# A change to a kernel

A Trainium2 kernel in Tile for eight cores. Each change is traced through the code before it is run; then its result is given, and at the end why.

## The inputs

From the reference program:

~~~python
D_MODEL = 1024
BATCH = 1
SEQ = 1024
DEPTH = 1
N_Q_HEADS = 8
N_KV_HEADS = 2
HEAD_DIM = 64
Q_GROUP = N_Q_HEADS // N_KV_HEADS
ATT_WIDTH = N_Q_HEADS * HEAD_DIM
KV_WIDTH = N_KV_HEADS * HEAD_DIM
WINDOW = 128
ATT_BLOCK = 128
SGU_WIDTH = D_MODEL // 2
SGU_GROUPS = 8
SGU_GROUP_DIM = SGU_WIDTH // SGU_GROUPS
SGU_CHUNK = 128
N_BRANCHES = 2
IN_WIDTH = ATT_WIDTH + 2 * KV_WIDTH + 2 * SGU_WIDTH + N_BRANCHES * D_MODEL
D_FF = 256 * ((8 * D_MODEL // 3 + 255) // 256)
CONV_WIDTH = 3
NORM_EPS = 1e-6
NEG_INF = -1e30
kernel_name = "hybrid_gated_swa_sgu_convffn"
_drawn_inputs = setup_float32
def setup_float32(seed: int = 0) -> dict:
    key = jax.random.key(0)
    ks = jax.random.split(key, 20)
    f32 = jnp.float32
    def nrm(k, shape, scale):
        return jax.random.normal(k, shape, f32) * scale
    return {
        "x": nrm(ks[0], (BATCH, SEQ, D_MODEL), 1.0),
        "mix_norm": 1.0 + nrm(ks[1], (DEPTH, D_MODEL), 0.05),
        "w_in": nrm(ks[2], (DEPTH, D_MODEL, IN_WIDTH), D_MODEL ** -0.5),
        "q_norm": 1.0 + nrm(ks[3], (DEPTH, HEAD_DIM), 0.05),
        "k_norm": 1.0 + nrm(ks[4], (DEPTH, HEAD_DIM), 0.05),
        "sinks": nrm(ks[5], (DEPTH, N_Q_HEADS), 0.5),
        "sgu_norm": 1.0 + nrm(ks[6], (DEPTH, SGU_WIDTH), 0.05),
        "w_s": nrm(ks[7], (DEPTH, SGU_GROUPS, SGU_CHUNK, SGU_CHUNK), SGU_CHUNK ** -0.5),
        "b_s": 1.0 + nrm(ks[8], (DEPTH, SGU_GROUPS, SGU_CHUNK), 0.1),
        "w_oa": nrm(ks[9], (DEPTH, ATT_WIDTH, D_MODEL), ATT_WIDTH ** -0.5),
        "w_ob": nrm(ks[10], (DEPTH, SGU_WIDTH, D_MODEL), SGU_WIDTH ** -0.5),
        "w_out": nrm(ks[11], (DEPTH, D_MODEL, D_MODEL), D_MODEL ** -0.5),
        "ffn_norm": 1.0 + nrm(ks[12], (DEPTH, D_MODEL), 0.05),
        "w_up": nrm(ks[13], (DEPTH, D_MODEL, 2 * D_FF), D_MODEL ** -0.5),
        "conv_w": nrm(ks[14], (DEPTH, CONV_WIDTH, 2 * D_FF), CONV_WIDTH ** -0.5),
        "conv_b": nrm(ks[15], (DEPTH, 2 * D_FF), 0.02),
        "w_down": nrm(ks[16], (DEPTH, D_FF, D_MODEL), D_FF ** -0.5),
    }
def setup_float32(seed=0):
    import zlib
    import numpy as np
    out = dict(_drawn_inputs(seed))
    spreads = {}
    factors = {'q_norm': 7.881, 'k_norm': 8.0, 'sinks': 200.0, 'sgu_norm': 4.398, 'conv_b': 4.12}
    for name, (base, spread) in spreads.items():
        noise = np.random.default_rng([zlib.crc32(name.encode()), seed]).standard_normal(out[name].shape)
        drawn = base * np.exp(spread * noise) if base else spread * noise
        out[name] = __import__('jax').numpy.asarray(drawn.astype(out[name].dtype))
    for name, factor in factors.items():
        out[name] = (out[name] * factor).astype(out[name].dtype)
    return out
def setup_inputs():
    return {k: jnp.asarray(v).astype(jnp.bfloat16) for k, v in setup_float32(0).items()}
~~~

## The kernel

This version passes the check below.

~~~python
import numpy as np
import ml_dtypes
from concourse import bass, mybir
from concourse.kernels.custom_comms.operand import get_peer_info
from concourse.libnrt import ArmIdentity
G = [list(range(8))]
ARMS = [ArmIdentity(k, n=128) for k in range(128)]
PA = {a.logical: a.pa for a in ARMS}
BF = mybir.dt.bfloat16
F32 = mybir.dt.float32
A = mybir.AluOpType
AF = mybir.ActivationFunctionType
AX = mybir.AxisListType
NFF = 11
LIM = 4
FLIM = 4
CH = [(0, 256), (256, 512), (512, 768), (768, 1024)]
def bc(ap, dim, n):
    shape = list(ap.shape)
    shape[dim] = n
    return ap.broadcast_to(shape)
def input_shard_spec():
    return {"x": (None, ("core_a", "core_b"), None)}
def _consts():
    bf = ml_dtypes.bfloat16
    i = np.arange(128)
    m_own = (i[:, None] <= i[None, :]).astype(np.float32)
    big = np.concatenate([m_own, 1.0 - m_own], 1)
    slopes = 2.0 ** -(np.arange(8) + 1.0)
    feat = np.zeros((8, 128, 22))
    for c in range(8):
        for b in range(2):
            for h in range(4):
                s = slopes[c % 2 * 4 + h]
                feat[c, :, (b * 4 + h) * 2] = -s * (b * 128 + i)
                feat[c, :, (b * 4 + h) * 2 + 1] = s
        for b in range(3):
            feat[c, :, 16 + b * 2] = 1.0
            feat[c, :, 17 + b * 2] = -1e30 if c < 2 and b == 0 else i + (b - 1) * 128.0
    mask = (i[None, :] <= i[:, None]).astype(np.int32)
    return big.astype(bf), feat.reshape(1024, 22).astype(bf), mask
def kernel(tc, ins, outs):
    nc = tc.nc
    out = outs[0]
    big_h, feat_h, mask_h = _consts()
    big_d = nc.inline_tensor(big_h, name="c_big")
    feat_d = nc.inline_tensor(feat_h, name="c_feat")
    mask_d = nc.inline_tensor(mask_h, name="c_mask")
    x = ins["x"][0]
    w_in = ins["w_in"][0].rearrange("(a p) f -> p a f", p=128)
    w_oa = ins["w_oa"][0].rearrange("(a p) f -> p a f", p=128)
    w_ob = ins["w_ob"][0].rearrange("(a p) f -> p a f", p=128)
    w_o = ins["w_out"][0].rearrange("(a p) f -> p a f", p=128)
    w_up = ins["w_up"][0].rearrange("(a p) f -> p a f", p=128)
    w_dn = ins["w_down"][0].rearrange("(a p) f -> p a f", p=128)
    phalf = nc.tensor.partition_id() % 2
    pother = (phalf + 1) % 2
    vhalf = nc.vector.partition_id() % 2
    vother = (vhalf + 1) % 2
    E = mybir.EngineType
    SYNC = mybir.DependencyInfo(mybir.DependencyClass.Sync, mybir.DependencyReason.SCHED_ONLY)
    with tc.sbuf_pool(name="sb", bufs=1) as sb, tc.sbuf_pool(name="wp", bufs=21) as wp, \
            tc.psum_pool(name="ps", bufs=8) as ps:
        def bank(dt=F32, n=512):
            return ps.tile([128, n], dt, name="bank", tag="bank")
        loads = []
        def ld(out, in_, lim=LIM):
            i = nc.sync.dma_start(out=out, in_=in_)
            if len(loads) >= lim:
                tc.add_manual_dep(i.ins, loads[-lim].ins.name, SYNC, reason="bounded queue")
            loads.append(i)
        def wtile(shape):
            return wp.tile(shape, BF, name="wchunk", tag="wchunk")
        def ld_cols(src, off, dyn=None):
            t = wtile([128, 8, 256])
            sl = bass.ds(dyn + off, 256) if dyn is not None else slice(off, off + 256)
            for k in range(2):
                ld(t[:, k * 4:(k + 1) * 4, :], src[:, k * 4:(k + 1) * 4, sl])
            return t
        wz = sb.tile([128, 512], BF, name="wz")
        nc.vector.memset(wz[:], 0.0)
        xs = [sb.tile([128, 1024], BF, name=f"x{b}") for b in range(2)]
        xs.insert(0, None)
        win = {}
        big = sb.tile([128, 256], BF, name="big")
        ident = sb.tile([128, 128], BF, name="ident")
        ld(xs[1][:], x[0:128, :])
        prm0 = sb.tile([8, 128], BF, name="prm0")
        nc.sync.dma_start(out=prm0[:], in_=ins["mix_norm"][0].rearrange("(a f) -> a f", f=128))
        ld(xs[2][:], x[128:256, :])
        m_own = big[:, 0:128]
        m_prev = big[:, 128:256]
        win["kv"] = ld_cols(w_in, 512)
        pid = nc.sync.partition_id()
        half = pid % 2
        other = (half + 1) % 2
        prm1 = sb.tile([8, 128], BF, name="prm1")
        prm = sb.tile([NFF, 8, 128], BF, name="prm")
        nc.gpsimd.memset(ident[:], 0.0)
        nc.gpsimd.affine_select(out=ident[:], in_=ident[:], compare_op=A.not_equal, fill=1.0, base=0,
                                pattern=[[-1, 128]], channel_multiplier=1)
        gqk = sb.tile([64, 2], BF, name="gqk")
        mask = sb.tile([128, 128], mybir.dt.int32, name="mask")
        cw = ins["conv_w"][0].rearrange("t (v h i f) -> (t v) h i f", v=2, h=2, f=128)
        cb = ins["conv_b"][0].rearrange("(v h i f) -> v h i f", v=2, h=2, f=128)
        win["q"] = ld_cols(w_in, 0, half * 256)
        feat = sb.tile([128, 22], BF, name="feat")
        nc.sync.dma_start(out=feat[:], in_=feat_d[bass.ds(pid * 128, 128), :])
        snk = sb.tile([128, 4], BF, name="snk")
        nc.sync.dma_start(out=snk[:], in_=bc(ins["sinks"][:, bass.ds(half * 4, 4)], 0, 128))
        win["sv"] = ld_cols(w_in, 1280, half * 256)
        win["su"] = ld_cols(w_in, 768, half * 256)
        win["g", 0, 0] = ld_cols(w_in, 1792, half * 512)
        nc.sync.dma_start(out=big[:], in_=big_d[:, :])
        nc.sync.dma_start(out=mask[:], in_=mask_d[:, :])
        wsr = sb.tile([128, 4, 128], BF, name="wsr")
        ld(wsr[:], ins["w_s"][0][bass.ds(half * 4, 4)].rearrange("g i j -> i g j"))
        sgg = sb.tile([128, 256], BF, name="sgg")
        nc.sync.dma_start(out=sgg[:], in_=bc(ins["sgu_norm"][:, bass.ds(half * 256, 256)], 0, 128))
        bsb = sb.tile([128, 2, 128], BF, name="bsb")
        for par in range(2):
            nc.sync.dma_start(out=bsb[par * 64:(par + 1) * 64], in_=bc(ins["b_s"][0].rearrange("(h t c) i -> h c t i", h=2, c=2)[bass.ds(half, 1), par], 0, 64))
        for s, c in ((0, 1), (1, 0), (1, 1)):
            win["g", s, c] = ld_cols(w_in, 1792 + s * 1024 + c * 256, half * 512)
        wab = []
        for src in (w_oa, w_ob):
            t = wtile([128, 4, 512])
            for k, hs in enumerate((half, other)):
                ld(t[:, k * 2:k * 2 + 2, :], src[:, bass.ds(hs * 2, 2), bass.ds(half * 512, 512)])
            wab.append(t)
        wo = []
        for n in range(2):
            t = wtile([128, 4, 512])
            for k in range(2):
                ld(t[:, k * 2:k * 2 + 2, :], w_o[:, bass.ds(half * 4 + k * 2, 2), n * 512:(n + 1) * 512])
            wo.append(t)
        nc.sync.dma_start(out=prm[:, 0:6, :], in_=cw[:, bass.ds(half, 1)].rearrange("g o i f -> (o i) g f"))
        nc.sync.dma_start(out=prm[:, 6:8, :], in_=cb[:, bass.ds(half, 1)].rearrange("g o i f -> (o i) g f"))
        wup_of = {}
        for j in range(6):
            nt = min(2, NFF - j * 2)
            for v in range(2):
                t = wtile([128, 8, 256])
                off = v * 2816 + j * 256
                nk = 2 if j < 3 else 4
                for k in range(0, 8, nk):
                    ld(t[:, k:k + nk, 0:128 * nt], w_up[:, k:k + nk, bass.ds(half * 1408 + off, 128 * nt)], FLIM)
                for i in range(nt):
                    wup_of[v, j * 2 + i] = t[:, :, i * 128:(i + 1) * 128]
        wd = {}
        for j in range(6):
            k0, k1 = j * 2, min(j * 2 + 2, NFF)
            t = wtile([128, 2, 1024])
            for k in range(k0, k1):
                ld(t[:, k - k0:k - k0 + 1, :], w_dn[:, bass.ds(half * NFF + k, 1), :], FLIM)
                wd[k] = t[:, k - k0, :]
        gsr = sb.tile([128, 2], F32, name="gsr")
        yl = sb.tile([128, 2, 2, 256], BF, name="yl")
        yr = sb.tile([128, 2, 2, 256], BF, name="yr")
        xr = sb.tile([128, 2, 512], BF, name="xr")
        hr = sb.tile([128, 8, 128], BF, name="hr")
        kva = sb.tile([128, 3, 132], BF, name="kva")
        nc.gpsimd.memset(kva[:, 0, 0:128], 0.0)
        rrp = sb.tile([128, 128], F32, name="rrp")
        hal = sb.tile([128, 2, 16], BF, name="hal")
        dr = sb.tile([128, 4, 256], BF, name="dr")
        evs = [sb.tile([128, 8, b - a], BF, name=f"ev{i}") for i, (a, b) in enumerate(CH)]
        nc.gpsimd.memset(hal[:], 0.0)
        nhalf = sb.tile([128, 8], F32, name="nhalf")
        nc.gpsimd.memset(nhalf[:], -0.5)
        eps4 = sb.tile([128, 1], F32, name="eps4")
        nc.gpsimd.memset(eps4[:], 4e-6)
        ones = sb.tile([128, 128], BF, name="ones")
        nc.gpsimd.memset(ones[:], 1.0)
        onesf = sb.tile([128, 128], F32, name="onesf")
        nc.gpsimd.memset(onesf[:], 1.0)
        epsc = sb.tile([128, 2], F32, name="epsc")
        nc.gpsimd.memset(epsc[:], 1e-6)
        def lnexp(dst, src, scale, bias):
            nc.scalar.activation(dst, src, AF.Ln, scale=scale, bias=bias)
            nc.scalar.activation(dst, dst, AF.Exp, scale=-0.5)
        def rstd(dst, src, eps):
            n = 1
            for d in list(dst.shape)[1:]:
                n *= d
            nc.gpsimd.tensor_scalar(dst, src, eps, None, A.add)
            nc.gpsimd.tensor_tensor(dst, dst, nhalf[:, 0:n], A.pow)
        with tc.collective(replica_groups=G,
                           shared_outs=[gsr[:], kva[:, 0, 0:128], yr[:, 0], yr[:, 1], xr[:, 0], xr[:, 1], hr[:], rrp[:], hal[:, 0], hal[:, 1], dr[:, 0], dr[:, 1], dr[:, 2], dr[:, 3]]
                           + [e[:] for e in evs],
                           sems=13) as cc, \
                tc.manual_schedule(engines={E.PE, E.Activation, E.DVE, E.Pool, E.SP}):
            s_gs, s_ya, s_ys, s_x0, s_x1, s_h0, s_ho, s_kv = cc.sems[0:8]
            s_d = cc.sems[8:10]
            s_o = cc.sems[10:13]
            def send(arm, to, dst, src, sem):
                info = get_peer_info(arm.pa, PA[to])
                cc.remote_dma(dst, src, remote_sem=sem, pid=info.peer_pid,
                              routing_id=info.peer_routing_id, dma_engine_mask=info.peer_dma_mask)
            def inc(src, dst):
                return bin(get_peer_info(PA[src], PA[dst]).peer_dma_mask).count("1")
            def pair_send(dst, src, sem):
                for arm in tc.SwitchCoreId(n=128, engines=[E.Pool]):
                    send(arm, arm.logical ^ 1, dst, src, sem)
            hx = sb.tile([128, 2, 8, 128], BF, name="hx")
            pv = sb.tile([128, 112], F32, name="pv")
            msq = sb.tile([128, 2], F32, name="msq")
            ssx = sb.tile([128, 2, 2], F32, name="ssx")
            rx = sb.tile([128, 2], F32, name="rx")
            hxn = sb.tile([128, 2, 8, 128], BF, name="hxn")
            def stats(b):
                xt = xs[b]
                sq = sb.tile([128, 1024], BF, name="scr", tag="scr", bufs=2)
                nc.scalar.activation(sq[:, 0:512], xt[:, 0:512], AF.Square, accum_out=ssx[:, 0, b - 1:b])
                nc.vector.scalar_tensor_tensor(sq[:, 512:1024], xt[:, 512:1024], 1.0, xt[:, 512:1024], A.mult, A.mult, accum_out=ssx[:, 1, b - 1:b])
            pts = {}
            def transp(b):
                pts[b] = []
                for a, e in PT[b]:
                    pt = bank(BF, 128 * (e - a))
                    pts[b].append(pt)
                    for c in range(a, e):
                        nc.tensor.transpose(pt[:, (c - a) * 128:(c - a + 1) * 128], xs[b][:, c * 128:(c + 1) * 128], ident[:])
            PT = {1: ((0, 5), (5, 8)), 2: ((0, 5), (5, 8))}
            def evac(b):
                e = PT[b][0][1]
                nc.vector.tensor_tensor(hx[:, b - 1, 0:e, :], pts[b][0][:].rearrange("p (a t) -> p a t", a=e),
                                        bc(pv[:, 0:e].unsqueeze(2), 2, 128), A.mult)
                for c in range(e, 8):
                    nc.scalar.activation(hx[:, b - 1, c, :], pts[b][1][:, (c - e) * 128:(c - e + 1) * 128], AF.Identity, scale=pv[:, c:c + 1])
            nc.scalar.preload_act_table_set("natural_log_exp_and_others")
            wb = bank()
            def warm(n):
                for i in range(n):
                    nc.tensor.matmul(wb[:], wz[:, 0:128], wz[:], start=True, stop=True)
            nc.tensor.matmul(wb[:, 0:128], wz[:, 0:128], wz[:, bass.ds(phalf * 128, 128)], start=True, stop=True)
            pT = bank(BF, 128)
            nc.gpsimd.dma_start(out=prm1[:], in_=ins["ffn_norm"][0].rearrange("(a f) -> a f", f=128))
            nc.gpsimd.dma_start(out=gqk[:, 0:1], in_=ins["q_norm"][0].rearrange("(d o) -> d o", o=1))
            nc.gpsimd.dma_start(out=gqk[:, 1:2], in_=ins["k_norm"][0].rearrange("(d o) -> d o", o=1))
            warm(2)
            nc.tensor.transpose(pT[:, 0:8], prm0[:], ident[0:8, 0:8])
            stats(1)
            nc.vector.tensor_copy(pv[:, 0:8], pT[:, 0:8])
            transp(1)
            transp(2)
            warm(1)
            evac(1)
            evac(2)
            stats(2)
            nc.vector.tensor_tensor(msq[:], ssx[:, 0], ssx[:, 1], A.add)
            KV = bank()
            wkv = win["kv"][:].rearrange("p k (c h d) -> p k c h d", c=2, h=2)
            def kv(b):
                for k in range(8):
                    nc.tensor.matmul(KV[:, b * 128:(b + 1) * 128], hx[:, b - 1, k, :], wkv[:, k, :, bass.ds(phalf, 1), :], start=k == 0, stop=k == 7)
            Q0 = bank()
            Q1 = bank()
            def qproj(b, k0, k1):
                for k in range(k0, k1):
                    nc.tensor.matmul((Q0, Q1)[b][:, 0:256], hx[:, b, k, :], win["q"][:, k, :], start=k == 0, stop=k == 7)
            kv(1)
            kv(2)
            lnexp(rx[:], msq[:], 1.0 / 1024, epsc[:, 0:1])
            x2t = sb.tile([128, 2, 8, 128], BF, name="x2t")
            def doubled(b):
                for pt, (a, e) in zip(pts[b], PT[b]):
                    nc.scalar.activation(x2t[:, b - 1, a:e, :].rearrange("p a t -> p (a t)"), pt[:], AF.Copy, scale=2.0)
            doubled(1)
            dg = sb.tile([128, 2, 128], F32, name="dg")
            nc.vector.tensor_tensor(dg[:], bc(ident[:].unsqueeze(1), 1, 2), bc(rx[:].unsqueeze(2), 2, 128), A.mult)
            for k in (0, 4):
                for b in range(2):
                    qproj(b, k, k + 4)
            RX = bank()
            nc.tensor.matmul(RX[:, 0:256], onesf[:], dg[:].rearrange("p b t -> p (b t)"), start=True, stop=True)
            rxs = sb.tile([128, 2, 128], F32, name="rxs")
            nc.scalar.copy(rxs[:].rearrange("p b t -> p (b t)"), RX[:, 0:256])
            epq = sb.tile([128, 2], F32, name="epq")
            nc.gpsimd.tensor_scalar(epq[:], msq[:], 1e-6 / 1024, 1e-12, A.mult, A.add)
            def xnorm(eng, b, a, e):
                eng.tensor_tensor(hxn[:, b, a:e, :], hx[:, b, a:e, :], bc(rxs[:, b].unsqueeze(1), 1, e - a), A.mult)
            qa = sb.tile([128, 8, 66], BF, name="qa")
            nc.gpsimd.tensor_copy(qa[:, :, 64:66], feat[:, 0:16].rearrange("p (h e) -> p h e", h=8))
            nc.gpsimd.tensor_copy(kva[:, :, 128:130], feat[:, 16:22].rearrange("p (c e) -> p c e", c=3))
            qsc = sb.tile([66, 1], F32, name="qsc")
            nc.gpsimd.memset(qsc[:], 1.0)
            nc.gpsimd.tensor_tensor(qsc[0:64, :], gqk[:, 0:1], gqk[:, 1:2], A.mult)
            nc.gpsimd.tensor_scalar(qsc[0:64, :], qsc[0:64, :], 0.125, None, A.mult)
            snf = sb.tile([128, 4], F32, name="snf")
            nsn = sb.tile([128, 4], F32, name="nsn")
            nc.gpsimd.tensor_copy(snf[:], snk[:])
            nc.gpsimd.tensor_scalar(nsn[:], snk[:], -1.0, None, A.mult)
            xnorm(nc.gpsimd, 1, 4, 8)
            nc.gpsimd.tensor_scalar(sgg[:], sgg[:], 512.0 ** 0.5, None, A.mult)
            xnorm(nc.vector, 0, 0, 4)
            xnorm(nc.vector, 1, 0, 4)
            xnorm(nc.vector, 0, 4, 8)
            kv4 = KV[:, 128:384].rearrange("p (j c d) -> p j c d", j=2, c=2)
            qk = sb.tile([128, 10], F32, name="qk")
            ksq = sb.tile([128, 2, 64], F32, name="ksq")
            nc.scalar.activation(ksq[:], kv4[:, :, 0, :], AF.Square)
            q4s = [Q[:, 0:256].rearrange("p (h d) -> p h d", h=4) for Q in (Q0, Q1)]
            qsqs = []
            for b in range(2):
                qsq = sb.tile([128, 4, 64], F32, name="scr", tag="scr", bufs=2)
                nc.scalar.activation(qsq[:], q4s[b], AF.Square)
                qsqs.append(qsq)
            doubled(2)
            nc.vector.tensor_reduce(qk[:, 8:10], ksq[:], AX.X, A.add)
            for b in range(2):
                nc.vector.tensor_reduce(qk[:, b * 4:b * 4 + 4], qsqs[b][:], AX.X, A.add)
            nc.vector.scalar_tensor_tensor(qk[:, 8:10], epq[:], 64.0, qk[:, 8:10], A.mult, A.add)
            nc.vector.scalar_tensor_tensor(qk[:, 0:8].rearrange("p (b h) -> p b h", b=2), bc(epq[:].unsqueeze(2), 2, 4), 64.0,
                                           qk[:, 0:8].rearrange("p (b h) -> p b h", b=2), A.mult, A.add)
            nc.vector.tensor_tensor(kva[:, 1:3, 0:64], kv4[:, :, 1, :], bc(rx[:].unsqueeze(2), 2, 64), A.mult)
            lnexp(qk[:], qk[:], 1.0 / 64, 0.0)
            nc.vector.tensor_tensor(kva[:, 1:3, 64:128], kv4[:, :, 0, :], bc(qk[:, 8:10].unsqueeze(2), 2, 64), A.mult)
            for arm in tc.SwitchCoreId(n=128, engines=[E.Pool]):
                L = arm.logical
                if L % 8 < 6:
                    send(arm, L + 2, kva[:, 0, 0:128], kva[:, 2, 0:128], s_kv)
                if L % 8 > 1:
                    cc.wait_inc(s_kv, inc(L - 2, L), acquire=[kva[:, 0, 0:128]])
            for b in range(2):
                nc.vector.tensor_tensor(qa[:, b * 4:b * 4 + 4, 0:64], q4s[b], bc(qk[:, b * 4:b * 4 + 4].unsqueeze(2), 2, 64), A.mult)
            SV = bank()
            def svproj(b):
                for k in range(8):
                    nc.tensor.matmul(SV[:, b * 256:(b + 1) * 256], hx[:, b, k, :], win["sv"][:, k, :], start=k == 0, stop=k == 7)
            svproj(0)
            svproj(1)
            UT = bank()
            for t in range(2):
                for k in range(8):
                    nc.tensor.matmul(UT[:, t * 256:(t + 1) * 256], win["su"][:, k, t * 128:(t + 1) * 128], hxn[:, 0:2, k, :],
                                     start=k == 0, stop=k == 7)
            gv = sb.tile([128, 2, 256], F32, name="gv")
            gss = sb.tile([128, 2], F32, name="gss")
            gsq = sb.tile([128, 2, 256], F32, name="scr", tag="scr", bufs=2)
            for b in range(2):
                nc.scalar.activation(gv[:, b, :], SV[:, b * 256:(b + 1) * 256], AF.Gelu_apprx_tanh, scale=rx[:, b:b + 1])
            for b in range(2):
                nc.scalar.activation(gsq[:, b, :], gv[:, b, :], AF.Square, accum_out=gss[:, b:b + 1])
            pair_send(gsr[:], gss[:], s_gs)
            uT = sb.tile([128, 512], BF, name="uT")
            nc.scalar.activation(uT[:], UT[:], AF.Gelu_apprx_tanh)
            nc.scalar.preload_act_table_set("exp_and_others")
            tg = [sb.tile([128, 4, 256], F32, name=f"tg{s}") for s in range(2)]
            gps = {}
            def gates(s, c, ts=(0, 1), k0=0, k1=8):
                if (s, c) not in gps:
                    gps[s, c] = bank()
                for t in ts:
                    for k in range(k0, k1):
                        nc.tensor.matmul(gps[s, c][:, t * 256:(t + 1) * 256], win["g", s, c][:, k, t * 128:(t + 1) * 128], hxn[:, 0:2, k, :],
                                         start=k == 0, stop=k == 7)
            def gtanh(s, c):
                nc.scalar.activation(tg[s][:, c * 2:c * 2 + 2, :].rearrange("p c t -> p (c t)"), gps[s, c][:], AF.Tanh, scale=0.5)
            negm = sb.tile([128, 8], F32, name="negm")
            den = sb.tile([128, 8], F32, name="den")
            es = sb.tile([128, 8], F32, name="es")
            rec = sb.tile([128, 8], F32, name="rec")
            P = sb.tile([128, 8, 128], BF, name="P")
            sps = []
            gates(0, 0, (0,))
            qT = sb.tile([66, 8, 128], BF, name="qT")
            for g in range(2):
                qTp = bank(BF, 512)
                for hh in range(4):
                    nc.tensor.transpose(qTp[0:66, hh * 128:(hh + 1) * 128], qa[:, g * 4 + hh, :], ident[:])
                nc.vector.tensor_scalar(qT[:, g * 4:g * 4 + 4, :].rearrange("p h t -> p (h t)"), qTp[0:66, :], qsc[:], None, A.mult)
            gates(0, 0, (1,), 0, 3)
            wT = sb.tile([128, 4, 128], BF, name="wT")
            wTp = bank(BF, 512)
            for g in range(4):
                nc.tensor.transpose(wTp[:, g * 128:(g + 1) * 128], wsr[:, g, :], ident[:])
            kTp = bank(BF, 384)
            for j in range(3):
                nc.tensor.transpose(kTp[0:66, j * 128:(j + 1) * 128], kva[:, j, 64:130], ident[:])
            kT = sb.tile([66, 3, 128], BF, name="kT")
            nc.vector.tensor_copy(kT[:].rearrange("p j t -> p (j t)"), kTp[0:66, :])
            nc.vector.tensor_tensor(wT[:], wTp[:].rearrange("p (g i) -> p g i", g=4), bc(m_own.unsqueeze(1), 1, 4), A.mult)
            gates(0, 0, (1,), 3, 8)
            for b in range(2):
                sp = bank()
                so = bank()
                sps.append((sp, so))
                for hh in range(4):
                    nc.tensor.matmul(sp[:, hh * 128:(hh + 1) * 128], qT[:, b * 4 + hh, :], kT[:, b, :], start=True, stop=True)
                    nc.tensor.matmul(so[:, hh * 128:(hh + 1) * 128], qT[:, b * 4 + hh, :], kT[:, b + 1, :], start=True, stop=True)
            for b in range(2):
                sp, so = sps[b]
                hs = slice(b * 4, b * 4 + 4)
                sp3 = sp[:].rearrange("p (h t) -> p h t", h=4)
                nc.vector.copy_predicated(sp3, bc(mask[:].unsqueeze(1), 1, 4), so[:].rearrange("p (h t) -> p h t", h=4))
                mx = sb.tile([128, 4], F32, name=f"mx{b}")
                nc.vector.tensor_reduce(mx[:], sp3, AX.X, A.max)
                nc.vector.scalar_tensor_tensor(negm[:, hs], mx[:], -1.0, nsn[:], A.mult, A.min)
                nc.vector.tensor_tensor(es[:, hs], snf[:], negm[:, hs], A.add)
                for hh in range(4):
                    h = b * 4 + hh
                    nc.scalar.activation(P[:, h, :], sp[:, hh * 128:(hh + 1) * 128], AF.Exp, bias=negm[:, h:h + 1], accum_out=den[:, h:h + 1])
                nc.scalar.activation(es[:, hs], es[:, hs], AF.Exp)
            gtanh(0, 0)
            gates(0, 1)
            cc.wait_inc(s_gs, 16, acquire=[gsr[:]])
            grs = sb.tile([128, 2], F32, name="grs")
            nc.gpsimd.tensor_tensor(grs[:], gss[:], gsr[:], A.add)
            rstd(grs[:], grs[:], 512e-6)
            vn = sb.tile([128, 2, 256], BF, name="vn")
            for b in range(2):
                nc.vector.scalar_tensor_tensor(vn[:, b, :], gv[:, b, :], grs[:, b:b + 1], sgg[:], A.mult, A.mult)
            for b in range(2):
                hs = slice(b * 4, b * 4 + 4)
                nc.vector.tensor_tensor(den[:, hs], den[:, hs], es[:, hs], A.add)
                nc.vector.reciprocal(rec[:, hs], den[:, hs])
                nc.vector.tensor_tensor(P[:, hs, :], P[:, hs, :], bc(rec[:, hs].unsqueeze(2), 2, 128), A.mult)
            gtanh(0, 1)
            gates(1, 0)
            gtanh(1, 0)
            mp = bank()
            for t in range(2):
                for b in range(2):
                    for par in range(2):
                        g = t * 2 + par
                        nc.tensor.matmul(mp[par * 64:(par + 1) * 64, t * 256 + b * 128:t * 256 + (b + 1) * 128],
                                         vn[:, b, g * 64:(g + 1) * 64], wT[:, g, :], start=True, stop=True, skip_group_check=True)
            PTb = [bank(BF, 512), bank(BF, 512)]
            PTo = sb.tile([128, 8, 128], BF, name="PTo")
            PTv = sb.tile([128, 8, 128], BF, name="PTv")
            def ptrans(b):
                for h in range(b * 4, b * 4 + 4):
                    nc.tensor.transpose(PTb[b][:, (h - b * 4) * 128:(h - b * 4 + 1) * 128], P[:, h, :], ident[:])
            def pmask(b):
                hs = slice(b * 4, b * 4 + 4)
                nc.vector.tensor_tensor(PTo[:, hs], PTb[b][:].rearrange("p (h t) -> p h t", h=4), bc(m_own.unsqueeze(1), 1, 4), A.mult)
                nc.vector.tensor_tensor(PTv[:, hs], PTb[b][:].rearrange("p (h t) -> p h t", h=4), bc(m_prev.unsqueeze(1), 1, 4), A.mult)
            sgm = sb.tile([128, 2, 2, 128], BF, name="sgm")
            nc.vector.tensor_tensor(sgm[:], mp[:].rearrange("p (t b i) -> p t b i", t=2, b=2), bc(bsb[:].unsqueeze(2), 2, 2), A.add)
            gates(1, 1, (0,), 0, 3)
            ptrans(0)
            gates(1, 1, (0,), 3, 8)
            pmask(0)
            nc.vector.tensor_tensor(yl[:, 1].rearrange("p t i -> p (t i)"), sgm[:].rearrange("p t b i -> p (t b i)"), uT[:], A.mult)
            pair_send(yr[:, 1], yl[:, 1], s_ys)
            ptrans(1)
            pmask(1)
            gates(1, 1, (1,))
            gtanh(1, 1)
            yp = bank()
            for b in range(2):
                for par in range(2):
                    o = yp[par * 64:(par + 1) * 64, b * 256:(b + 1) * 256]
                    for j, pt in enumerate((PTv, PTo)):
                        nc.tensor.matmul(o, kva[:, b + j, 0:64], pt[:, b * 4 + par:b * 4 + 4:2, :],
                                         start=j == 0, stop=j == 1, skip_group_check=True)
            nc.vector.tensor_copy(yl[:, 0].rearrange("p t (b i) -> p b t i", b=2), yp[:].rearrange("p (b t i) -> p b t i", b=2, t=2))
            pair_send(yr[:, 0], yl[:, 0], s_ya)
            id05 = sb.tile([128, 128], BF, name="id05")
            nc.gpsimd.tensor_scalar(id05[:], ident[:], 0.5, None, A.mult)
            mT = sb.tile([128, 2, 4, 128], BF, name="mT")
            blocks = ((pother, vother), (phalf, vhalf))
            yv = [t[:].rearrange("p s k (b i) -> p s k b i", b=2) for t in (yl, yr)]
            mm = {}
            def merge(s, j, rem):
                if not rem:
                    mm[s, j] = bank()
                for c in range(4):
                    for k in range(2):
                        nc.tensor.matmul(mm[s, j][:, c * 128:(c + 1) * 128], wab[s][:, rem * 2 + k, c * 128:(c + 1) * 128],
                                         yv[rem][:, s, k, bass.ds(blocks[j][0], 1), :],
                                         start=(not rem) and c == 0 and k == 0, stop=rem == 1 and k == 1, skip_group_check=True)
            zz = {}
            def gated(s, j, c0=0, c1=4):
                if (s, j) not in zz:
                    zz[s, j] = sb.tile([128, 4, 1, 128], F32, name="mz", tag="mz", bufs=4)
                tgv = tg[s][:].rearrange("p c (b i) -> p c b i", b=2)[:, c0:c1, bass.ds(blocks[j][1], 1), :]
                nc.vector.scalar_tensor_tensor(zz[s, j][:, c0:c1], tgv, 1.0, mm[s, j][:, c0 * 128:c1 * 128].rearrange("p (c o i) -> p c o i", c=c1 - c0, o=1),
                                               A.add, A.mult)
            def mixed(j, c0, c1, eng=nc.vector):
                eng.tensor_tensor(mT[:, j, c0:c1].rearrange("p c t -> p (c t)"), zz[0, j][:, c0:c1].rearrange("p c o i -> p (c o i)"),
                                        zz[1, j][:, c0:c1].rearrange("p c o i -> p (c o i)"), A.add)
            for j in range(2):
                merge(1, j, 0)
            cc.wait_inc(s_ys, 16, acquire=[yr[:, 1]])
            for j in range(2):
                merge(1, j, 1)
                gated(1, j)
            merge(0, 0, 0)
            cc.wait_inc(s_ya, 16, acquire=[yr[:, 0]])
            merge(0, 0, 1)
            for c in (0, 2):
                gated(0, 0, c, c + 2)
            for c in (0, 2):
                mixed(0, c, c + 2)
            for rem in range(2):
                merge(0, 1, rem)
            gated(0, 1)
            mixed(1, 0, 2)
            mixed(1, 2, 4, nc.gpsimd)
            cT = bank(BF, 128)
            for g in range(8):
                nc.tensor.transpose(cT[:, g * 12:g * 12 + NFF], prm[:, g, :], ident[0:NFF, 0:NFF])
            nc.tensor.transpose(cT[:, 96:104], prm1[:], ident[0:8, 0:8])
            nc.scalar.copy(pv[:, 8:16], cT[:, 96:104])
            nc.scalar.copy(pv[:, 16:112].rearrange('p (g i) -> p g i', g=8)[:, :, 0:NFF], cT[:, 0:96].rearrange('p (g i) -> p g i', g=8)[:, :, 0:NFF])
            xsn = sb.tile([128, 2, 512], BF, name="xsn")
            OC = ((0, 4), (4, 6), (6, 8))
            ow = []
            for a, b in OC:
                om = bank(F32, (b - a) * 128)
                ow.append(om)
            oms = [bank(), bank()]
            for k0, n in ((0, 0), (2, 0), (0, 1), (2, 1)):
                om = oms[n]
                for c in range(4):
                    for k in range(k0, k0 + 2):
                        nc.tensor.matmul(om[:, c * 128:(c + 1) * 128], wo[n][:, k, c * 128:(c + 1) * 128], mT[:, 0, k, :],
                                         start=c == 0 and k == 0, stop=k == 3, skip_group_check=True)
                if k0 == 0:
                    continue
                nc.vector.tensor_tensor(xsn[:, n].rearrange('p (c o t) -> p c o t', c=4, o=1), om[:].rearrange('p (c o t) -> p c o t', c=4, o=1),
                                        x2t[:, bass.ds(vother, 1), n * 4:n * 4 + 4, :].rearrange('p o c t -> p c o t'), A.add)
            for arm in tc.SwitchCoreId(n=128, engines=[E.Pool]):
                for n in range(2):
                    send(arm, arm.logical ^ 1, xr[:, n], xsn[:, n], (s_x0, s_x1)[n])
            x2b = hxn[:, 0]
            sq2 = sb.tile([128, 8, 128], BF, name="scr", tag="scr", bufs=2)
            hraw = hxn[:, 1]
            def v3(om, a, b):
                return om[:].rearrange("p (a t) -> p a t", a=b - a)
            def ownmm(n, cs=None):
                a, b = OC[n]
                for c in cs or range(a, b):
                    for k in range(4):
                        nc.tensor.matmul(ow[n][:, (c - a) * 128:(c - a + 1) * 128], wo[c // 4][:, k, c % 4 * 128:(c % 4 + 1) * 128], mT[:, 1, k, :],
                                         start=c == a and k == 0, stop=k == 3, skip_group_check=True)
            def recv(n, a, b):
                o = OC[n][0]
                nc.vector.tensor_tensor(x2b[:, a:b, :], ow[n][:, (a - o) * 128:(b - o) * 128].rearrange("p (a t) -> p a t", a=b - a),
                                        xr[:, a // 4, a % 4 * 128:(a % 4 + b - a) * 128].rearrange("p (a t) -> p a t", a=b - a), A.add)
            def gained(a, b):
                for c in range(a, b):
                    nc.vector.tensor_scalar(hraw[:, c, :], x2b[:, c, :], pv[:, 8 + c:9 + c], None, A.mult)
            def squared(a, b):
                nc.scalar.activation(sq2[:, a:b, :], x2b[:, a:b, :], AF.Square)
            ownmm(0)
            ownmm(1)
            ownmm(2)
            nc.scalar.preload_act_table_set("abs_reciprocal_sqrt_and_small")
            cc.wait_inc(s_x0, 16, acquire=[xr[:, 0]])
            recv(0, 0, 1)
            recv(0, 1, 2)
            gained(0, 1)
            recv(0, 2, 4)
            gained(1, 4)
            squared(0, 4)
            cc.wait_inc(s_x1, 16, acquire=[xr[:, 1]])
            recv(1, 4, 6)
            recv(2, 6, 8)
            gained(4, 6)
            gained(6, 8)
            squared(4, 6)
            squared(6, 8)
            rb = bank(F32, 128)
            def colsum(a, b):
                for c in range(a, b):
                    nc.tensor.matmul(rb[:], ones[:], sq2[:, c, :], start=c == 0, stop=c == 7)
            gT = sb.tile([128, 2, NFF, 128], BF, name="gT")
            zs = {}
            EARLY = 3
            def up_own(v, i, k0, k1):
                if k0 == 0:
                    zs[v, i] = bank()
                for k in range(k0, k1):
                    nc.tensor.matmul(zs[v, i][:, 132:260], wup_of[v, i][:, k, :], hraw[:, k, :], start=k == 0, stop=k == 7)
            def zscale(v, i):
                nc.vector.tensor_tensor(zs[v, i][:, 132:260], zs[v, i][:, 132:260], rr[:], A.mult)
            for k in range(4):
                for v, i in ((0, 0), (1, 0), (0, 1), (1, 1)):
                    up_own(v, i, k, k + 1)
            colsum(0, 4)
            up_own(0, 2, 0, 4)
            up_own(0, 0, 4, 6)
            colsum(4, 8)
            up_own(1, 0, 4, 6)
            up_own(0, 0, 6, 8)
            up_own(1, 0, 6, 8)
            rr = sb.tile([128, 128], F32, name="rr")
            nc.scalar.activation(rr[:], rb[:], AF.Abs_reciprocal_sqrt, scale=1.0 / 1024, bias=eps4[:, 0:1])
            H = sb.tile([128, 8, 260], BF, name="H")
            hl = sb.tile([128, 16], BF, name="hl")
            nc.vector.tensor_tensor(hl[:].rearrange("p (a t) -> p a t", a=8), hraw[:, :, 126:128], bc(rr[:, 126:128].unsqueeze(1), 1, 8), A.mult)
            for arm in tc.SwitchCoreId(n=128, engines=[E.Pool]):
                L = arm.logical
                r = L % 8
                send(arm, L ^ 1, hr[:], hraw, s_h0)
                send(arm, L ^ 1, rrp[:], rr[:], s_h0)
                if r % 2 == 0:
                    send(arm, L + 1, hal[:, 1], hl[:], s_ho)
                    nc.gpsimd.tensor_copy(hal[:, 0], hl[:])
                elif r < 7:
                    send(arm, L + 1, hal[:, 1], hl[:], s_ho)
                    send(arm, L + 2, hal[:, 0], hl[:], s_ho)
            for i in range(1, EARLY):
                for v in range(2):
                    up_own(v, i, 4 if i == 1 or (v, i) == (0, 2) else 0, 8)
            up_own(0, 3, 0, 8)
            up_own(1, 3, 0, 8)
            nc.scalar.preload_act_table_set("silu_and_others")
            def h_own(a):
                nc.vector.tensor_tensor(H[:, a:a + 4, 132:260], hraw[:, a:a + 4, :], bc(rr[:].unsqueeze(1), 1, 4), A.mult)
            for i in range(2):
                for v in range(2):
                    zscale(v, i)
            cc.wait_inc(s_h0, 32, acquire=[hr[:], rrp[:]])
            for eng, a, b in ((nc.gpsimd, 4, 6), (nc.gpsimd, 6, 8), (nc.vector, 0, 2), (nc.vector, 2, 4)):
                eng.tensor_tensor(H[:, a:b, 2:130], hr[:, a:b, :], bc(rrp[:].unsqueeze(1), 1, b - a), A.mult)
            for arm in tc.SwitchCoreId(n=128, engines=[E.Pool]):
                L = arm.logical
                r = L % 8
                if r > 1 and r % 2 == 1:
                    cc.wait_inc(s_ho, inc(L - 1, L) + inc(L - 2, L), acquire=[hal[:, 0], hal[:, 1]])
                elif r > 0:
                    cc.wait_inc(s_ho, inc(L - 1, L), acquire=[hal[:, 1]])
            for s in range(2):
                nc.vector.tensor_copy(H[:, :, s * 130:s * 130 + 2], hal[:, s].rearrange("p (a t) -> p a t", a=8))
            zscale(0, 2)
            zscale(1, 2)
            zscale(0, 3)
            zscale(1, 3)
            h_own(0)
            h_own(4)
            def up(v, i):
                n = 132 if (v, i) in zs else 260
                if n == 260:
                    zs[v, i] = bank()
                for k in range(8):
                    nc.tensor.matmul(zs[v, i][:, 0:n], wup_of[v, i][:, k, :], H[:, k, 0:n], start=k == 0, stop=k == 7)
            t0s = {}
            def zview(v, i):
                return zs[v, i][:, 0:260].rearrange("p (s t) -> p s t", s=2)
            def tap2(v, i):
                c = 16 + v * 12 + i
                t0 = t0s[v, i] = sb.tile([128, 2, 128], F32, name=f"t0{v}", tag=f"t0{v}", bufs=3)
                nc.scalar.activation(t0[:], zview(v, i)[:, :, 2:130], AF.Identity, bias=pv[:, c + 72:c + 72 + 1],
                                     scale=pv[:, c + 48:c + 48 + 1])
            def tap(v, i, n):
                c = 16 + v * 12 + i
                nc.vector.scalar_tensor_tensor(t0s[v, i][:], zview(v, i)[:, :, n:n + 128], pv[:, c + n * 24:c + n * 24 + 1], t0s[v, i][:], A.mult, A.add)
            def glu(i):
                sg = sb.tile([128, 2, 128], F32, name="sg", tag="sg", bufs=2)
                nc.scalar.activation(sg[:], t0s[0, i][:], AF.Silu)
                (nc.vector if i == NFF - 1 else nc.gpsimd).tensor_tensor(gT[:, :, i, :], sg[:], t0s[1, i][:], A.mult)
            for i in range(NFF):
                for v in range(2):
                    up(v, i)
                tap2(0, i)
                if i == NFF - 1:
                    tap(1, i - 1, 0)
                tap(0, i, 1)
                if 0 < i < NFF - 1:
                    tap(1, i - 1, 0)
                tap(0, i, 0)
                tap2(1, i)
                tap(1, i, 1)
                if i > 0:
                    glu(i - 1)
            tap(1, NFF - 1, 0)
            glu(NFF - 1)
            dsn = sb.tile([128, 4, 256], BF, name="dsn")
            pb = {}
            def part(ci, k0, k1):
                a, b = CH[ci]
                if k0 == 0:
                    pb[ci] = bank(F32, b - a)
                for k in range(k0, k1):
                    nc.tensor.matmul(pb[ci][:], gT[:, 0, k, :], wd[k][:, a:b], start=k == 0, stop=k == NFF - 1)
                if k1 == NFF:
                    nc.scalar.copy(dsn[:, ci], pb[ci][:])
                    pair_send(dr[:, ci], dsn[:, ci], s_d[max(ci - 2, 0)])
            yts = {}
            res = {}
            def pieces(ci):
                a, b = CH[ci]
                return ((a, b),) if ci < 3 else ((a, a + 128), (a + 128, b))
            def residual(ci):
                for a, b in pieces(ci):
                    o = res[a] = bank(F32, b - a)
                    for c in range(a // 128, b // 128):
                        nc.tensor.matmul(o[:, c * 128 - a:c * 128 - a + 128], x2b[:, c, :], id05[:], start=c * 128 == a, stop=False, skip_group_check=True)
            def own(ci):
                yt = yts[ci] = sb.tile([128, CH[ci][1] - CH[ci][0]], BF, name=f"yt{ci}")
                for a, b in pieces(ci):
                    for k in range(NFF):
                        nc.tensor.matmul(res[a][:], gT[:, 1, k, :], wd[k][:, a:b], start=False, stop=k == NFF - 1, skip_group_check=True)
                if ci == 0:
                    cc.wait_inc(s_d[0], 48, acquire=[dr[:, 0], dr[:, 1], dr[:, 2]])
                elif ci == 3:
                    cc.wait_inc(s_d[1], 16, acquire=[dr[:, 3]])
                for a, b in pieces(ci):
                    u = slice(a - CH[ci][0], b - CH[ci][0])
                    nc.vector.tensor_tensor(yt[:, u], res[a][:], dr[:, ci, u], A.add)
            def deliver(cis, sem):
                for arm in tc.SwitchCoreId(n=128, engines=[E.Pool, E.SP]):
                    L = arm.logical
                    r = L % 8
                    if r > 0:
                        for ci in cis:
                            send(arm, L - r, evs[ci][:, r, :], yts[ci][:], s_o[sem[ci]])
                        continue
                    for ci in cis:
                        a, b = CH[ci]
                        nc.sync.dma_start(out=out[0][0:128, a:b], in_=yts[ci][:])
                    for ci in cis:
                        a, b = CH[ci]
                        group = [c for c in cis if sem[c] == sem[ci]]
                        if ci == group[0]:
                            cc.wait_inc(s_o[sem[ci]], len(group) * sum(inc(L + j, L) for j in range(1, 8)), acquire=[evs[c][:] for c in group])
                        nc.sync.dma_start(out=out[0].rearrange("(r p) f -> p r f", r=8)[:, 1:8, a:b], in_=evs[ci][:, 1:8, :])
            part(0, 0, NFF - 2)
            part(1, 0, NFF - 2)
            residual(0)
            residual(1)
            part(0, NFF - 2, NFF)
            part(1, NFF - 2, NFF)
            part(2, 0, NFF)
            own(0)
            own(1)
            deliver((0, 1), {0: 0, 1: 0})
            part(3, 0, NFF)
            residual(2)
            residual(3)
            own(2)
            own(3)
            deliver((2, 3), {2: 1, 3: 2})
~~~

## The check

Each version is built for the chip and then run in the instruction-level simulator with its race detector on. The run must end, and the outputs must be finite and agree with the reference within bounds. A version can fail by a data race, a semaphore race, a deadlock, NaN or inf, wrong values, a read of memory that it has not written, or a refusal by the build. The simulator fills memory that was never written with NaN and refuses most reads of bytes that still belong to an earlier tile. Tile gives a tile its slot at its first write; tiles of one tag take their slots in the order in which the code first writes them, while other ready work may be reordered; a deadlock over slots is found when the kernel is built.

## Change 1, to the kernel above

~~~diff
--- before.py
+++ after.py
@@ -437,7 +437,7 @@
                 nc.vector.tensor_tensor(PTo[:, hs], PTb[b][:].rearrange("p (h t) -> p h t", h=4), bc(m_own.unsqueeze(1), 1, 4), A.mult)
                 nc.vector.tensor_tensor(PTv[:, hs], PTb[b][:].rearrange("p (h t) -> p h t", h=4), bc(m_prev.unsqueeze(1), 1, 4), A.mult)
             sgm = sb.tile([128, 2, 2, 128], BF, name="sgm")
-            nc.vector.tensor_tensor(sgm[:], mp[:].rearrange("p (t b i) -> p t b i", t=2, b=2), bc(bsb[:].unsqueeze(2), 2, 2), A.add)
+            nc.gpsimd.tensor_tensor(sgm[:], mp[:].rearrange("p (t b i) -> p t b i", t=2, b=2), bc(bsb[:].unsqueeze(2), 2, 2), A.add)
             gates(1, 1, (0,), 0, 3)
             ptrans(0)
             gates(1, 1, (0,), 3, 8)
~~~

### Trace

1. The diff has one hunk. The add that fills `sgm` changes its issuing engine from `nc.vector` to `nc.gpsimd`. The operands stay the same: output `sgm[:]` (SBUF, BF, [128, 2, 2, 128]), first input `mp[:]` rearranged to [128, 2, 2, 128], second input `bsb[:].unsqueeze(2)` broadcast over dim 2 to [128, 2, 2, 128]. No semaphore, tag, shape or index changes.

2. Where does `mp` live? The line is `mp = bank()`, and `bank` returns `ps.tile([128, n], dt, name="bank", tag="bank")`, with `ps` opened by `tc.psum_pool(name="ps", bufs=8)`. So `mp` is a PSUM tile of [128, 512] F32, 2048 bytes per partition, exactly one bank. Its writers are the eight matmuls of the loops over t, b and par: for t=0, b=0, par=0 the output is `mp[0:64, 0:128]`; for t=0, b=1, par=1 it is `mp[64:128, 128:256]`; for the last trip t=1, b=1, par=1 it is `mp[64:128, 384:512]`. Together they cover all 128 partitions by 512 columns, so the content is written before the add reads it. Unwritten memory is not the concern.

3. Is there an SBUF copy of `mp` between the matmuls and the add? The lines between are the `PTb`, `PTo` and `PTv` allocations, the definitions of `ptrans` and `pmask`, and `sgm = sb.tile(...)`. None copies `mp`. The `in0` operand of the changed instruction is therefore the PSUM tile itself, viewed through `rearrange`, which changes the access pattern and not the memory.

4. May GpSimd read that operand? The Trainium skill's page on PSUM states that GpSimd has neither read nor write access to PSUM, and that an operation on it with a PSUM operand fails the back end's verifier with "GPSIMD Instructions cannot access PSUM". This is a property of the instruction as built, independent of schedule and data. The call names the engine explicitly as `nc.gpsimd`, so there is no engine choice left to make that would route it elsewhere.

5. Do the other Pool computations in the kernel avoid PSUM, so that the rule agrees with the passing code? `xnorm(nc.gpsimd, 1, 4, 8)` reads `hx` and `rxs`, both from `sb`; `rxs` is the SBUF copy that `nc.scalar.copy(rxs[:]..., RX[:, 0:256])` makes of the bank `RX`. `mixed(1, 2, 4, nc.gpsimd)` reads `zz[0, 1]` and `zz[1, 1]`, which are `mz` tiles from `sb`, and writes `mT`. The H multiplications on Pool read `hr` and `rrp` from SBUF. `glu` reads `sg` and `t0s`, also SBUF. `epq` comes from `msq`, SBUF. Each keeps to SBUF, so the changed line would be the only Pool instruction with a PSUM operand.

6. Are the other operands fit? `bsb` is [128, 2, 128]; `unsqueeze(2)` gives [128, 2, 1, 128] and `bc(..., 2, 2)` gives [128, 2, 2, 128], matching the output. `bsb` is written by two DMAs over partitions 0 to 63 and 64 to 127 before the add. The output `sgm` is an ordinary SBUF tile. Only the first input breaks a rule.

7. Would moving the add cause an order fault first? In the Pool stream it would follow the earlier `rstd(grs[:], ...)` work and stand before `pair_send(yr[:, 1], yl[:, 1], s_ys)`. The send's source `yl[:, 1]` is produced by Vector from `sgm`, so the Pool add precedes its consumer's send in code order: add, Vector multiply, send. No cycle appears in these lines. `mp` has no later reader, so its bank is released after this one add whichever engine runs it. A run-time fault would in any case come after the instruction is accepted.

8. Weighing: a single explicit Pool instruction takes a PSUM bank as input, which the hardware has no path for and which is checked statically. That is certain on every schedule and is met before any simulation of values. Races and wrong values need a run that this operand should prevent. The forecast is a refusal by the build.

Verdict before the run: the build refuses it (chance of passing: 2 in 100).

### Result

The version was refused by the build.

~~~text
ValueError: I-931 (InstTensorTensor): ins[0], tensor 'bank_917', is in PSUM, which the Pool engine (nc.gpsimd) cannot read or write, and the compiler refuses it. Issue this instruction on nc.vector or nc.scalar, or give it a tensor in SBUF
~~~

## Trying a fix

Steps 2 to 4 already found this fault. The message's 'bank_917' is the tile `mp = bank()`, ins[0] of the `sgm` add, and the Pool engine cannot read it in PSUM. A repair can supply an SBUF copy of `mp`; ScalarE can make it, and the add stays on Pool.

~~~diff
--- before.py
+++ after.py
@@ -438,5 +438,7 @@
                 nc.vector.tensor_tensor(PTv[:, hs], PTb[b][:].rearrange("p (h t) -> p h t", h=4), bc(m_prev.unsqueeze(1), 1, 4), A.mult)
             sgm = sb.tile([128, 2, 2, 128], BF, name="sgm")
-            nc.gpsimd.tensor_tensor(sgm[:], mp[:].rearrange("p (t b i) -> p t b i", t=2, b=2), bc(bsb[:].unsqueeze(2), 2, 2), A.add)
+            mps = sb.tile([128, 512], F32, name="scr", tag="scr", bufs=2)
+            nc.scalar.copy(mps[:], mp[:])
+            nc.gpsimd.tensor_tensor(sgm[:], mps[:].rearrange("p (t b i) -> p t b i", t=2, b=2), bc(bsb[:].unsqueeze(2), 2, 2), A.add)
             gates(1, 1, (0,), 0, 3)
             ptrans(0)
~~~

The Pool add now reads `mps` and `bsb`, both in SBUF, and float32 keeps its input exact. The `scr` slots already hold 2048 bytes per partition, so no space is added; the previous holders are finished before `mps` and `sq2` need them. The new risk is order: the copy stands in the ScalarE queue before `gtanh(1, 1)`, but `mp` needs only earlier work, so no cycle should appear. Chance of passing: 93 in 100.

The patched version passed the check.

The run confirms that the build accepts the Pool add once its first input is in SBUF, and that values and order hold in the simulator; it was not run on a chip. The patch cures the fault: no Pool instruction reads PSUM any more. It keeps the add off Vector, but gives ScalarE a copy ahead of `gtanh(1, 1)` and makes the add wait for it. The printed code shows no other place to mend.

## Why change 1 failed

GpSimd can neither read nor write PSUM, and a `rearrange` changes only the view of a tile, never its memory. The rule comes from the message and, equally, from the Trainium skill's PSUM page. In the kernel that passed, the same add was issued on `nc.vector`, which may read PSUM; that alone protected it.

The build refuses the version of change 1, so no program exists for it and nothing reaches a chip.

The trace in hindsight. The forecast was right. Step 4 decided it, resting on steps 2 and 3. Recounted: 512 F32 values are 2048 bytes, one bank; two values each of t, b and par give eight matmuls, which cover 128 partitions by 512 columns; `bsb` broadcasts to [128, 2, 2, 128]. The pass of the patched version bears out step 5's contrast, since the build then refused no Pool instruction, and step 6's account of the other operands. Step 7's order of add, multiply and send ran there too, with a ScalarE copy in front, and brought no race or deadlock; the verdict did not need it.

To carry over. When a compute instruction is moved to `nc.gpsimd`, trace every operand back through its views to the pool that allocated it; a tile from `tc.psum_pool` makes the build refuse the instruction.
